# A change to a kernel

A Trainium2 kernel in raw Bass for eight cores. Each change is traced through the code before it is run; then its result is given, and at the end why.

## The inputs

From the reference program:

~~~python
D_MODEL = 1024
BATCH = 16
SEQ = 2048
DEPTH = 1
DEC_BATCH = 16
DEC_SEQ = 64
PAST_LEN = 4096
CHUNK = 64
N_MEM = 256
H_A = 8
DH_A = 64
BAND_CHUNKS = 8
WIN_A = BAND_CHUNKS * CHUNK
REL_CLIP = 128
H_B = 4
DH_B = 64
H_M = 4
DH_M = 128
D_A = H_A * DH_A
D_B = H_B * 2 * DH_B
D_M = H_M * DH_M
N_BRANCH = 3
D_IN = 3 * D_A + 3 * D_B + D_M + N_BRANCH * D_MODEL
D_FF = 2816
CONV_W = 3
Q_BLOCK = 128
EPS = 1e-6
NEG_INF = -1e30
def setup_inputs(seed: int = 0) -> dict:
    key = jax.random.key(seed)
    ks = iter(jax.random.split(key, 40))
    def nrm(shape, scale=1.0):
        return jax.random.normal(next(ks), shape, jnp.float32) * scale
    a_buf = min(WIN_A, PAST_LEN)
    return {
        "x_prompt": nrm((BATCH, SEQ, D_MODEL)),
        "x_sample": nrm((DEC_BATCH, DEC_SEQ, D_MODEL)),
        "mem_prompt": nrm((BATCH, N_MEM, D_MODEL)),
        "cache_a_k": nrm((DEPTH, DEC_BATCH, a_buf, H_A, DH_A)),
        "cache_a_v": nrm((DEPTH, DEC_BATCH, a_buf, H_A, DH_A)),
        "cache_b_k": nrm((DEPTH, DEC_BATCH, PAST_LEN, H_B, 2 * DH_B)),
        "cache_b_v": nrm((DEPTH, DEC_BATCH, PAST_LEN, H_B, 2 * DH_B)),
        "cache_mem_k": nrm((DEPTH, DEC_BATCH, N_MEM, H_M, DH_M)),
        "cache_mem_v": nrm((DEPTH, DEC_BATCH, N_MEM, H_M, DH_M)),
        "state_ffn_conv": nrm((DEPTH, DEC_BATCH, CONV_W - 1, D_FF)),
        "g_mix": 1.0 + nrm((DEPTH, D_MODEL), 0.02),
        "w_in": nrm((DEPTH, D_MODEL, D_IN), D_MODEL ** -0.5),
        "b_gate": nrm((DEPTH, N_BRANCH * D_MODEL), 0.02),
        "rel_bias": nrm((DEPTH, H_A, 2 * REL_CLIP + 1), 0.1),
        "lam_q": nrm((DEPTH, 2, DH_B), 0.1),
        "lam_k": nrm((DEPTH, 2, DH_B), 0.1),
        "g_sub": 1.0 + nrm((DEPTH, 2 * DH_B), 0.02),
        "g_mem": 1.0 + nrm((DEPTH, D_MODEL), 0.02),
        "w_mem_kv": nrm((DEPTH, D_MODEL, 2 * D_M), D_MODEL ** -0.5),
        "w_oa": nrm((DEPTH, D_A, D_MODEL), D_A ** -0.5),
        "w_ob": nrm((DEPTH, D_B, D_MODEL), D_B ** -0.5),
        "w_om": nrm((DEPTH, D_M, D_MODEL), D_M ** -0.5),
        "w_out": nrm((DEPTH, D_MODEL, D_MODEL), D_MODEL ** -0.5),
        "g_ffn": 1.0 + nrm((DEPTH, D_MODEL), 0.02),
        "w_up": nrm((DEPTH, D_MODEL, 2 * D_FF), D_MODEL ** -0.5),
        "w_conv": nrm((DEPTH, CONV_W, D_FF), CONV_W ** -0.5),
        "b_conv": nrm((DEPTH, D_FF), 0.02),
        "w_down": nrm((DEPTH, D_FF, D_MODEL), D_FF ** -0.5),
        "g_final": 1.0 + nrm((D_MODEL,), 0.02),
    }
~~~

## The kernel

This version passes the check below. Parts that the changes do not touch are left out, as marked.

~~~python
import numpy as np
from contextlib import ExitStack
import concourse.bass as bass
import concourse.mybir as mybir
from concourse.bass_utils import run_bass_kernel_spmd
F32 = mybir.dt.float32
BF16 = mybir.dt.bfloat16
AF = mybir.ActivationFunctionType
ALU = mybir.AluOpType
AX = mybir.AxisListType
D = 1024
KD = 8
SEQ = 2048
TS = 512
NSTEP = SEQ // TS
DFF = 2816
NFF = 22
LPAST = 4096
EPS = 1e-6
# ... lines 20 to 25 stand in the diff
        self.handle = handle
        self.count = 0
class Values:
# ... lines 29 to 39 left out
    def up(self, name, *events):
        s = self.sema(name)
        s.count += 1
        for ev in events:
            self.events[ev] = (name, s.count)
        return s.handle, 1
    def up_dma(self, name, *events):
        s = self.sema(name)
        s.count += 16
        for ev in events:
            self.events[ev] = (name, s.count)
        return s.handle, 16
# ... lines 52 to 54 left out
        return self.known is not None and event in self.known.events
# ... lines 56 to 68 left out
    def wait_ge(self, *event):
        if self.values.known is None:
            return
        name, value = self.values.known.events[event]
        if self.passed.get(name, 0) < value:
            self.passed[name] = value
            self.e.wait_ge(self.values.sema(name).handle, value)
def build_nc():
    known = None
    for _ in range(2):
# ... lines 79 to 84 left out
def program(nc, es, v):
    pe, act, dve, pool, sp = [Engine(e, v) for e in (nc.tensor, nc.scalar, nc.vector, nc.gpsimd, nc.sync)]
    def din(name, shape):
        return nc.dram_tensor(name, list(shape), F32, kind="ExternalInput").ap()
    def dout(name, shape):
        return nc.dram_tensor(name, list(shape), F32, kind="ExternalOutput").ap()
    def sb(name, shape, dt):
        return es.enter_context(nc.sbuf_tensor("s_" + name, list(shape), dt))
    xp = din("xp", [2, SEQ, D]); xs = din("xs", [2, 64, D]); memp = din("memp", [2, 256, D])
    cak = din("cak", [2, 512, 512]); cav = din("cav", [2, 512, 512])
# ... lines 95 to 103 stand in the diff
    relT_d = din("relT", [128, 8, 640]); rbfar_d = din("rbfar", [128, 8])
    ident_d = din("ident", [128, 128]); kmq_d = din("kmq", [128, 128])
    posB_d = din("posB", [128, 16]); posS_d = din("posS", [128, 33])
# ... lines 107 to 116 left out
    strip = sb("strip", [128, 8, 640], BF16)
# ... lines 118 to 123 left out
    gb = sb("gb", [128, 3, D], F32)
    kbT = sb("kbT", [128, 4, SEQ], BF16); vb = sb("vb", [128, 16, 4, 130], BF16)
# ... lines 126 to 129 left out
    U = sb("U", [128, NFF, TS], BF16)
    omT = sb("omT", [128, 4, TS], BF16)
    oaT, obT = U[:, 12:16, :], U[:, 16:20, :]
    ring = sb("ring", [128, NRING, RING_COLS], BF16)
# ... lines 134 to 136 left out
    wk = sb("wk", [128, 6, 512], F32)
    abuf = sb("abuf", [128, 3, 514], F32)
# ... lines 139 to 150 left out
    qmT = lambda h: U[:, 8 + h, :]
    SAMPLE = 8
    prompt = lambda n: n < SAMPLE
# ... lines 154 to 163 stand in the diff
            norms += [("mix", n + 1, i) for i in range(len(tiles(n + 1)))]
        norms += [("fin", n, i) for i in range(len(tiles(n)))]
        loads += [(n, ("in", g)) for _, g in PROJ] + [(n, ("mg", f)) for f in range(8)]
        loads += [(n, ("out", g)) for g in range(2)] + [(n, ("up", c)) for c in range(NFF // 2)]
# ... lines 168 to 202 stand in the diff
            pe.wait_ge("free", g - 7)
        return ps[g % 7]
# ... lines 205 to 215 left out
        kind, n, i = key[0], key[1], key[2]
# ... lines 217 to 222 left out
        return staged(key) and key[0] in ("tva", "tvb", "tmv")
# ... lines 224 to 240 left out
    def s_ahead(n, i):
        k = ahead_no[(n, i)]
        if k >= 3:
            pn, pi = ahead[k - 3]
            sp.wait_ge("xn", norm_no[("mix", pn, pi)])
        for f in (6, 7):
            sp.wait_ge("m", n - 1, f)
        if k % 3:
            sp.wait_ge("ffn", n - 1, NFF - 1)
        c0, tsz = tiles(n)[i]
        src = xp[n // 4, (n % 4) * TS + c0:(n % 4) * TS + c0 + tsz, :] if prompt(n) else xs[i, :, :]
        sp.e.dma_start(out=x_rows("mix", n, i)[0:tsz, :], in_=src).then_inc(*v.up_dma("ahead%d" % (k % 3), ("xin", "mix", n, i)))
# ... lines 253 to 255 left out
        if kind in ("mix", "mem"):
# ... lines 257 to 269 left out
    def a_hT(kind, n, i, c0, tsz):
        u = norm_no[(kind, n, i)]
        if by_act(i):
            act.wait_ge("tr", u)
            act.e.activation(out=hT[:, :, c0:c0 + tsz], in_=psT.rearrange("p (k c) -> p k c", k=KD)[:, :, 0:tsz],
                             func=AF.Copy).then_inc(*v.up("a_hT", ("hT", u), ("bank7", v.of("bank7", ("norm", u)))))
    def d_xn(kind, n, i, tsz):
        u = norm_no[(kind, n, i)]
        dve.wait_ge("rstd", u)
        dve.wait_ge("gain", kind, 0)
# ... lines 280 to 282 left out
        dve.e.scalar_tensor_tensor(out=xn[0:tsz, u % 2, :], in0=x_rows(kind, n, i)[0:tsz, :], scalar=stat[0:tsz, u % 32:u % 32 + 1],
                                   in1=gb[0:tsz, g, :], op0=ALU.mult, op1=ALU.mult).then_inc(*v.up("d_xn", ("xn", u)))
# ... lines 285 to 291 left out
        for i in range(4 if kind == "mem" else len(tiles(n))):
            pe.wait_ge("hT", norm_no[(kind, n, i)])
    def a_stage(key, bk, tsz, ncol, dst):
# ... lines 295 to 304 left out
        act.e.dma_start(out=dst, in_=stg[0:tsz, s % 3, 0:ncol]).then_inc(*v.up_dma("stored%d" % (s % 3), ("stored", s)))
# ... lines 306 to 315 left out
    def p_copy(key, dst, tsz):
        s = v.of("stg", key)
        pool.wait_ge("stg", s)
        pool.e.tensor_copy(out=dst, in_=stg[0:tsz, s % 3, :].rearrange("p (h d) -> p h d", h=dst.shape[1])).then_inc(*v.up("p_vcopy", ("vcopy", s), ("vrow", key)))
    def t_fm(key, wv, c0, K, rhs, ncols, kpart=128):
# ... lines 321 to 324 left out
    def t_tm(key, lhs, tsz, wv, ncol, K, waits=None):
        bk = begin(key)
        for k in range(K):
            if waits is not None:
                pe.wait_ge(*waits(k))
# ... lines 330 to 336 stand in the diff
        for i in range(4):
            t_norm("mem", 0, i, 128)
        t_wait_hT("mem", 0)
# ... lines 340 to 349 left out
        for i in range(4):
            v.number("stg", ("tmv", 0, i))
            t_tm(("tmv", 0, i), lambda k: hT[:, k, i * 128:(i + 1) * 128], 128, wv, 512, KD)
        t_slot_done(("mem", 0), ("mem", 1))
    def a_mem():
# ... lines 355 to 383 stand in the diff
            p_load_x(0, i)
        for i in range(4):
            p_copy(("tmv", 0, i), mv[:, i, :, 0:128], 128)
    def p_load_x(n, i):
        c0, tsz = tiles(n)[i]
        src = xp[n // 4, (n % 4) * TS + c0:(n % 4) * TS + c0 + tsz, :] if prompt(n) else xs[i, :, :]
        if n == 0:
            pool.wait_ge("xn", norm_no[("mem", 0, i)])
        else:
            pool.wait_ge("stored_y", n - 1, i)
        pool.e.dma_start(out=xt[0:tsz, i, :], in_=src).then_inc(*v.up_dma("xin%d" % i, ("xres", n, i), *([("xin", "mix", 0, i)] if n == 0 else [])))
# ... lines 395 to 404 left out
        if kind in ("tka", "tva"):
# ... lines 406 to 409 left out
        for kind, g in PROJ:
# ... lines 411 to 414 left out
    def t_proj(n):
        t_wait_hT("mix", n)
        for kind, g, fm, tm in proj_parts(n):
# ... lines 418 to 422 left out
            if tm:
                for i, (c0, tsz) in enumerate(tiles(n)):
                    key = ("t" + kind, n, i)
                    if staged(key):
                        v.number("stg", key)
                    t_tm(key, lambda k: hT[:, k, c0:c0 + tsz], tsz, wv, 512, KD)
# ... lines 429 to 434 stand in the diff
                    act.e.activation(out=fm_dst(kind, n, c), in_=bank((kind, n, c))[:, 0:ntok(n)], func=AF.Copy
                                     ).then_inc(*v.up("a_ev", ("ev", (kind, n, c)), freed((kind, n, c))))
            if tm:
                for i, (c0, tsz) in enumerate(tiles(n)):
# ... lines 439 to 441 left out
                    elif by_act(i):
                        act.wait_ge("full", key)
                        act.e.activation(out=va[:, (4 * n + i) % 8, :, 0:64], in_=bank(key).rearrange("p (h d) -> p h d", h=8), func=AF.Copy
# ... lines 445 to 450 stand in the diff
                    dve.e.tensor_copy(out=fm_dst(kind, n, c), in_=bank((kind, n, c))[:, 0:ntok(n)]
                                      ).then_inc(*v.up("d_ev", ("ev", (kind, n, c)), freed((kind, n, c))))
            if tm:
                for i, (c0, tsz) in enumerate(tiles(n)):
# ... lines 455 to 457 left out
                    elif not by_act(i):
                        dve.wait_ge("full", key)
# ... lines 460 to 466 stand in the diff
                if not pool_copies(key):
                    continue
                if prompt(n):
                    dst = va[:, (4 * n + i) % 8, :, 0:64] if kind == "va" else vb[:, (4 * n + i) % 16, :, 0:128]
                else:
                    dst = va[0:64, i, :, 0:64] if kind == "va" else vb[0:64, i, :, 0:128]
# ... lines 473 to 505 left out
    def t_qk(n, its, i):
        kind, h, kt, j, q0, q1, u, first, last = its[i]
# ... lines 508 to 510 left out
        if kind == "M":
            pe.wait_ge("ev", ("qm", n, h))
            for x in range(2):
                m = pe.e.matmul(ps[s + x][:, 0:TS], lhsT=mkT[:, h, (2 * (n // 4) + x) * 128:(2 * (n // 4) + x + 1) * 128], rhs=U[:, 8 + h, :], start=True, stop=True)
        else:
            if first:
                pe.wait_ge("ev", ("qa" if kind == "A" else "qb", n, h))
# ... lines 518 to 523 left out
        kind, h, kt, j, q0, q1, u, first, last = its[i]
# ... lines 525 to 540 left out
    def t_turn(n, u):
# ... lines 542 to 545 left out
            m = pe.e.transpose(out=psT[:, i * 128:(i + 1) * 128], in_=onorm[:, u % 2, i, :], identity=ident[:, :])
# ... lines 547 to 552 stand in the diff
                pe.wait_ge("ev", (kind, n, c))
        for kind in ("tva", "tvb"):
# ... lines 555 to 569 left out
    def a_exp(n, its, i):
        kind, h, kt, j, q0, q1, u, first, last = its[i]
# ... lines 572 to 585 left out
        c0, bias = (max(q0, 256), biasB0[:, 1, o:o + 1]) if h == 0 else (q0, biasB[:, h, o:o + 1])
        act.e.activation(out=p(c0, TS), in_=sc(c0, TS), func=AF.Exp, bias=bias, scale=0.125
                         ).then_inc(*v.up("a_exp", ("exp", n, i), *own))
    def a_attn(n):
        its = items(n)
        for i in range(len(its) + 5):
            if i < len(its):
                a_exp(n, its, i)
            for u in at(its, i, 4):
                if UNITS[u][0] == "B":
                    r = ssb[:, u % 2, :]
                    act.wait_ge("ssq_b", n, u)
                    act.e.activation(out=r, in_=r, func=AF.Ln, bias=EPS, scale=1.0 / 128.0).then_inc(*v.up("a_sq", ("lnsq_b", n, u)))
                    act.wait_ge("lnsq_b", n, u)
                    act.e.activation(out=r, in_=r, func=AF.Exp, scale=-0.5).then_inc(*v.up("a_sq", ("rsub", n, u)))
    def d_mask(n, its, i):
        kind, h, kt, j, q0, q1, u, first, last = its[i]
# ... lines 603 to 613 left out
    def d_norm(n, u):
        kind, h = UNITS[u]
        slot = u % 2
# ... lines 617 to 661 left out
    def d_attn(n):
# ... lines 663 to 665 left out
        for i in range(len(its) + 7):
# ... lines 667 to 676 left out
            for u in at(its, i, EMPTY):
                dve.wait_ge("turn", n, u)
                dst = oaT[:, u, :] if u < 4 else omT[:, u - 4, :] if u < 8 else obT[:, u - 8, :]
# ... lines 680 to 682 left out
        for i, (kind, h, kt, j, q0, q1, u, first, last) in enumerate(its):
# ... lines 684 to 695 left out
    def with_finish(its):
        ends = {i: it for i, it in enumerate(its) if it[8]}
        for i, it in enumerate(its):
            done = [ends[i - 2]] if i - 2 in ends else []
# ... lines 700 to 703 left out
        kind, h, m, mt, q0, q1, u, first, last = its[i]
# ... lines 705 to 709 left out
        kind, h, m, mt, q0, q1, u, first, last = its[i]
# ... lines 711 to 775 left out
        bb, kind, j = x
# ... lines 777 to 785 left out
    def a_kT(x):
        if by_act(k_no[x]):
            k_ready(act, x)
            dst, src = k_dst(x)
            act.e.activation(out=dst, in_=src, func=AF.Copy
                             ).then_inc(*v.up("a_kT", ("kT", k_no[x]), ("bank7", v.of("bank7", ("k", x)))))
    def d_kT(x):
        if not by_act(k_no[x]):
            k_ready(dve, x)
            dst, src = k_dst(x)
            dve.e.tensor_copy(out=dst, in_=src).then_inc(*v.up("d_kT", ("kT", k_no[x]), ("bank7", v.of("bank7", ("k", x)))))
    def p_kin(x):
        bb, kind, j = x
        q = k_no[x]
        src = {"A": cak, "B": cbk, "M": cmk}[kind][bb, j * 128:(j + 1) * 128, :]
# ... lines 801 to 811 left out
        src = {"A": cav, "B": cbv}[kind][bb, j * 128:(j + 1) * 128, :]
# ... lines 813 to 1004 left out
        for i, it, done in with_finish(its):
# ... lines 1006 to 1012 left out
        for i, it, done in with_finish(its):
# ... lines 1014 to 1021 left out
    def t_merge(n):
# ... lines 1023 to 1042 left out
        for cg in range(2):
            t_slot(n, ("out", cg))
        for i, (c0, tsz) in enumerate(tiles(n)):
            for cg in range(2):
                t_tm(("out", n, i, cg), lambda k: U[:, k, c0:c0 + tsz], tsz, so[cg], 512, KD, waits=lambda k: ("m", n, k))
            if i >= 2:
                t_norm("ffn", n, i - 2, tsz)
        for cg in range(2):
            t_slot_done(n, ("out", cg))
# ... lines 1052 to 1057 stand in the diff
                if f >= 2:
                    act.wait_ge("m", n, f - 2)
                elif prompt(n):
# ... lines 1061 to 1063 left out
                act.e.activation(out=wk[:, (f % 2) * 3 + bb, 0:c], in_=bank(key)[:, 0:c], func=AF.Sigmoid,
                                 bias=bg[:, bb * 8 + f:bb * 8 + f + 1]).then_inc(*v.up("a_gate", ("gate", n, f, bb), freed(key)))
# ... lines 1066 to 1077 stand in the diff
                r = xt[0:tsz, i, cg * 512:(cg + 1) * 512]
                dve.wait_ge("xres", n, i)
                dve.wait_ge("full", key)
                dve.e.tensor_tensor(out=r, in0=bank(key)[0:tsz, 0:512], in1=r, op=ALU.add
# ... lines 1082 to 1087 stand in the diff
        d_xn("ffn", n, last, tsz)
# ... lines 1089 to 1095 stand in the diff
            pool.e.tensor_tensor(out=g[0], in0=g[0], in1=g[1], op=ALU.add).then_inc(*v.up("p_m", ("m01", n, f)))
            pool.wait_ge("gmul", n, f, 2)
            pool.wait_ge("m01", n, f)
            pool.e.tensor_tensor(out=U[:, f, 0:c], in0=g[0], in1=g[2], op=ALU.add).then_inc(*v.up("p_m", ("m", n, f)))
# ... lines 1100 to 1102 left out
        for kind, cc in keys:
# ... lines 1104 to 1115 left out
    def t_ffn(n):
# ... lines 1117 to 1133 left out
        if last_t(n) or not prompt(n):
            for _, _, hb in segs(n):
# ... lines 1136 to 1138 left out
                pe.wait_ge("hist", n, NFF - 1, hb)
# ... lines 1140 to 1143 left out
        for cg in range(2):
            for part, (k0, k1) in enumerate(DN_K):
# ... lines 1146 to 1156 left out
                if part < 2:
                    m.then_inc(*v.up("pe_gemm", ("dn_part", n, cg, part)))
                t_slot_done(n, ("dn", cg, part))
                i = 3 * cg + part - 1
# ... lines 1161 to 1172 stand in the diff
                act.wait_ge("conv", n, c - 3)
                act.wait_ge("hist", n, c - 3, segs(n)[-1][2])
            elif n:
                act.wait_ge("conv", n - 1, NFF - 3 + (c - (NFF % 3)) % 3)
                act.wait_ge("hist", n - 1, NFF - 1, segs(n - 1)[-1][2])
# ... lines 1178 to 1184 left out
        if last_t(n) or not prompt(n):
            for _, _, hb in segs(n):
# ... lines 1187 to 1195 left out
                dst = (pconv[n // 4] if prompt(n) else sconv[hb]).rearrange("j (c p) -> c j p", p=128)
                act.e.dma_start(out=dst, in_=stg[0:NFF, s % 3, 0:256].rearrange("c (j p) -> c j p", j=2)
# ... lines 1198 to 1203 stand in the diff
        if nxt:
# ... lines 1205 to 1210 stand in the diff
            if c < 3:
# ... lines 1212 to 1229 left out
        def res2(cg):
            for i, (c0, tsz) in enumerate(tiles(n)):
                key = ("dn", n, cg, i)
                r = xt[0:tsz, i, cg * 512:(cg + 1) * 512]
                dve.wait_ge("full", key)
# ... lines 1235 to 1254 stand in the diff
                pool.wait_ge("conv", n, c - 3)
            elif n:
                pool.wait_ge("conv", n - 1, NFF - 3 + (c - (NFF % 3)) % 3)
# ... lines 1258 to 1265 left out
            for q0, m, hb in segs(n):
                a0 = q0 + 2 * hb
                pool.e.tensor_copy(out=ahist[:, hb, c, :], in_=abuf[:, s, a0 + m:a0 + m + 2]).then_inc(*v.up("p_hist", ("hist", n, c, hb)))
    def a_fin(n):
        for i, (c0, tsz) in enumerate(tiles(n)):
            a_stats("fin", n, i, tsz)
            act.wait_ge("yfin", n, i)
            dst = y_p[n // 4, (n % 4) * TS + c0:(n % 4) * TS + c0 + tsz, :] if prompt(n) else y_s[i, :, :]
            act.e.dma_start(out=dst, in_=xt[0:tsz, i, :]).then_inc(*v.up_dma("stored_y%d" % i, ("stored_y", n, i)))
    def d_fin(n):
        for i, (c0, tsz) in enumerate(tiles(n)):
            u = norm_no[("fin", n, i)]
            dve.wait_ge("rstd", u)
            dve.wait_ge("gain", "fin", 0)
            dve.e.scalar_tensor_tensor(out=xt[0:tsz, i, :], in0=xt[0:tsz, i, :], scalar=stat[0:tsz, u % 32:u % 32 + 1],
                                       in1=gb[0:tsz, 2, :], op0=ALU.mult, op1=ALU.mult).then_inc(*v.up("d_fin", ("yfin", n, i)))
    def p_fin(n):
# ... lines 1283 to 1319 stand in the diff
        dve.e.memset(ones[:], 1.0)
        dve.e.memset(onesf[:], 1.0)
        dve.wait_ge("const")
        dve.e.tensor_scalar(out=gsubs[:], in0=gsubs[:], scalar1=1.0 - LAM_INIT, scalar2=None, op0=ALU.mult)
        dve.e.tensor_scalar(out=gsubr[:], in0=gsubr[:], scalar1=1.0 - LAM_INIT, scalar2=None, op0=ALU.mult)
        dve.e.tensor_scalar(out=nrb[:], in0=rbfar[:], scalar1=-1.0, scalar2=None, op0=ALU.mult).then_inc(*v.up("d_set", ("nrb",)))
        dve.e.tensor_tensor(out=wk[:, 0, 0:128], in0=wk[:, 0, 0:128], in1=wk[:, 0, 128:256], op=ALU.mult).then_inc(*v.up("d_set", ("qk_lam",)))
        dve.wait_ge("qk_lam")
        dve.e.tensor_reduce(out=lams[:, 0:1], in_=wk[:, 0, 0:64], axis=AX.X, op=ALU.add)
        dve.e.tensor_reduce(out=lams[:, 1:2], in_=wk[:, 0, 64:128], axis=AX.X, op=ALU.add).then_inc(*v.up("d_set", ("lams",)))
        for h in range(4):
            dve.e.tensor_scalar(out=biasB[:, h, :], in0=wk[:, 1, 0:16], scalar1=SLOPES[h], scalar2=None, op0=ALU.mult)
            dve.e.tensor_scalar(out=biasS[:, h, :], in0=wk[:, 1, 16:49], scalar1=SLOPES[h], scalar2=None, op0=ALU.mult)
        for i in range(2):
            dve.e.tensor_scalar(out=biasB0[:, i, :], in0=wk[:, 1, 0:16], scalar1=SLOPES[0],
                                scalar2=SLOPES[0] * (128.0 if i == 0 else -128.0), op0=ALU.mult, op1=ALU.add)
        dve.e.tensor_scalar(out=wk[:, 0, 256:384], in0=wk[:, 0, 256:384], scalar1=0.0, scalar2=None, op0=ALU.max
                            ).then_inc(*v.up("d_set", ("kmq",)))
        dve.wait_ge("mc")
        for h in range(4):
            dve.e.memset(mcorr[64:128, h, 0:64], 0.0)
        dve.wait_ge("strip", 7)
        dve.e.memset(strip[64:128, :, 0:64], 0.0)
        dve.e.memset(strip[0:64, :, 576:640], 0.0)
        dve.wait_ge("elam")
        dve.e.tensor_tensor(out=nlam[:], in0=lams[:, 1:2], in1=lams[:, 0:1], op=ALU.subtract).then_inc(*v.up("d_set", ("nlam0",)))
        dve.wait_ge("nlam0")
        dve.e.tensor_scalar(out=nlam[:], in0=nlam[:], scalar1=-LAM_INIT, scalar2=None, op0=ALU.add).then_inc(*v.up("d_set", ("setup_d",)))
        dve.wait_ge("setup_d")
    def a_setup():
        act.wait_ge("lams")
        act.e.activation(out=lams[:], in_=lams[:], func=AF.Exp).then_inc(*v.up("a_set", ("elam",)))
        act.wait_ge("kmq")
        for h in range(4):
            x = act.e.activation(out=mcorr[:, h, :], in_=wk[:, 0, 256:384], func=AF.Exp, scale=-2.0 * SLOPES[h])
# ... lines 1355 to 1369 stand in the diff
                for i in range(4):
                    t_norm("mix", n, i, 128)
# ... lines 1372 to 1378 left out
                    t_sM(bb)
# ... lines 1380 to 1389 stand in the diff
            a_proj(n)
            if prompt(n):
# ... lines 1392 to 1397 left out
            a_merge(n)
# ... lines 1399 to 1408 stand in the diff
            d_proj(n)
            if prompt(n):
# ... lines 1411 to 1419 left out
    def gpsimd_program():
        p_setup()
        for n in range(9):
            if prompt(n) and n % 4 == 0:
                if n:
                    pool.wait_ge("full", ("cs", 3, 0))
                    pool.e.memset(ahist[:, 0, :, :], 0.0).then_inc(*v.up("p_set", ("hist0",)))
# ... lines 1427 to 1435 left out
            p_ffn(n)
            p_fin(n)
# ... lines 1438 to 1448 stand in the diff
                    s_ahead(n + 1, 0)
                if key == ("dn", 0, 2):
# ... lines 1451 to 1454 left out
            if (n, key) == (8, ("in", 5)):
                for i in range(2):
                    sp.e.dma_start(out=sa_k[i, 0:448, :], in_=cak[i, 64:512, :]).then_inc(*v.up_dma("stored_c", ("stored_c",)))
                    sp.e.dma_start(out=sa_v[i, 0:448, :], in_=cav[i, 64:512, :]).then_inc(*v.up_dma("stored_c", ("stored_c",)))
            if (n, key) == (8, ("in", 1)):
                sp.wait_ge("full", ("cs", 7, 0))
                sp.e.dma_start(out=ahist[:, :, :, :], in_=sconvT[:, :, :, :]).then_inc(*v.up_dma("hist_in", ("hist_in",)))
        for s in range(3):
            sp.wait_ge("stored", max(x for x in range(v.count("stg")) if x % 3 == s))
        for i in range(4):
            sp.wait_ge("stored_y", 8 if i < 2 else 7, i)
        sp.wait_ge("stored_c")
    tensor_program()
    scalar_program()
    vector_program()
# ... lines 1470 to 1475 stand in the diff
           w_up, w_conv, b_conv, w_down, g_final):
    f = lambda a: np.ascontiguousarray(np.asarray(a, dtype=np.float32))
# ... lines 1478 to 1480 left out
    g4 = f(np.stack([np.tile(np.asarray(g).reshape(1, D), (128, 1)) for g in (g_mix[0], g_mem[0], g_ffn[0], g_final)]))
    bgT = f(np.asarray(b_gate[0]).reshape(24, 128).T)
    wcT = f(np.asarray(w_conv[0]).reshape(3, NFF, 128).transpose(2, 1, 0))
    bcT = f(np.asarray(b_conv[0]).reshape(NFF, 128).T)
    gsub = f(np.asarray(g_sub[0]).reshape(128, 1))
    gsubr = f(np.tile(np.asarray(g_sub[0]).reshape(1, 128), (128, 1)))
    lamq = f(np.tile(np.asarray(lam_q[0]).reshape(1, 128), (128, 1)))
    lamk = f(np.tile(np.asarray(lam_k[0]).reshape(1, 128), (128, 1)))
    p_ = np.arange(128)[:, None]
    x_ = np.arange(640)[None, :]
    idx = np.clip(x_ - p_, -128, 128) + 128
    rb = np.asarray(rel_bias[0])
    relT = f(rb[:, idx].transpose(1, 0, 2))
    rbfar = f(np.tile(rb[:, 256].reshape(1, 8), (128, 1)))
    ident = np.eye(128, dtype=np.float32)
# ... lines 1496 to 1503 stand in the diff
        sl = slice(2 * c, 2 * c + 2)
        m = dict(shared)
# ... lines 1506 to 1524 left out
~~~

## The check

Each version is built for the chip and then run in the instruction-level simulator with its race detector on. The run must end, and the outputs must be finite and agree with the reference within bounds. A version can fail by a data race, a semaphore race, a deadlock, NaN or inf, wrong values, a read of memory that it has not written, or a refusal by the build. The simulator fills memory that was never written with NaN and refuses most reads of bytes that still belong to an earlier tile.

## Change 1, to the kernel above

~~~diff
--- before.py
+++ after.py
@@ -20,6 +20,10 @@
 LAM_INIT = 0.2
 NRING = 3
 RING_COLS = 4608
+DN_K = ((0, 8), (8, 16), (16, 22))
+PROJ = (("ka", 1), ("kb", 4), ("va", 2), ("vb", 5), ("qa", 0), ("qb", 3), ("qm", 6))
+SLOT_KEYS = [("mem", 0), ("mem", 1)] + [("in", g) for _, g in PROJ] + [("mg", f) for f in range(8)] + [("out", 0), ("out", 1)] \
+    + [("up", c) for c in range(NFF // 2)] + [("dn", cg, part) for cg in range(2) for part in range(3)]
 SLOPES = [2.0 ** (-8.0 * (h + 1) / 4.0) for h in range(4)]
 class Signal:
     def __init__(self, handle):
@@ -95,9 +99,7 @@
     cbk = din("cbk", [2, LPAST, 512]); cbv = din("cbv", [2, LPAST, 512])
     cmk = din("cmk", [2, 256, 512]); cmv = din("cmv", [2, 256, 512])
     sconvT = din("sconvT", [128, 2, NFF, 2])
-    w_in = din("w_in", [D, 6656]); w_mem = din("w_mem", [D, 1024])
-    w_oa = din("w_oa", [512, D]); w_ob = din("w_ob", [512, D]); w_om = din("w_om", [512, D])
-    w_out = din("w_out", [D, D]); w_up = din("w_up", [D, 2 * DFF]); w_down = din("w_down", [DFF, D])
+    wslots = din("wslots", [len(SLOT_KEYS), 128, RING_COLS])
     g4 = din("g4", [4, 128, D])
     bgT = din("bgT", [128, 24]); wcT = din("wcT", [128, NFF, 3]); bcT = din("bcT", [128, NFF])
     gsub = din("gsub", [128, 1]); gsubr_d = din("gsubr", [128, 128]); lamq = din("lamq", [128, 128]); lamk = din("lamk", [128, 128])
@@ -154,10 +156,8 @@
     ntok = lambda n: TS if prompt(n) else 128
     tiles = lambda n: [(i * 128, 128) for i in range(4)] if prompt(n) else [(0, 64), (64, 64)]
     last_t = lambda n: prompt(n) and n % 4 == 3
-    DN_K = ((0, 8), (8, 16), (16, 22))
     norms = [("mem", 0, i) for i in range(4)] + [("mix", 0, i) for i in range(4)]
     loads = [(("mem", 0), ("mem", 0)), (("mem", 0), ("mem", 1))]
-    PROJ = (("ka", 1), ("kb", 4), ("va", 2), ("vb", 5), ("qa", 0), ("qb", 3), ("qm", 6))
     for n in range(9):
         norms += [("ffn", n, i) for i in range(len(tiles(n)))]
         if n < SAMPLE:
@@ -168,35 +168,57 @@
         loads += [(n, ("dn", cg, part)) for cg in range(2) for part in range(3)]
     norm_no = {key: u for u, key in enumerate(norms)}
     load_no = {key: w for w, key in enumerate(loads)}
-    slot_keys = [key for _, key in loads[:36]]
-    slot_no = {key: i for i, key in enumerate(slot_keys)}
+    slot_no = {key: i for i, key in enumerate(SLOT_KEYS)}
     tr_before = lambda u: [w for w in range(u - 2, -1, -2) if norms[w][0] != "fin"][:1]
-    wscr = nc.dram_tensor("wscr", [len(slot_keys), 128, RING_COLS + 256], BF16, kind="Internal").ap()
-    def w_cols(W, c0, ncol):
-        return W.rearrange("(k p) c -> p k c", p=128)[:, :, c0:c0 + ncol]
-    w_down_v = w_down.rearrange("(k p) c -> p k c", p=128)
-    def slot_parts(key):
-        kind, i = key[:2]
-        if kind == "mem":
-            return [(0, KD, 512, w_cols(w_mem, i * 512, 512), 128, 512)]
-        if kind == "in":
-            return [(0, KD, 512, w_cols(w_in, i * 512, 512), 128, 512)]
-        if kind == "mg":
-            parts = [(512 * j, 4, 128, w_cols(w, i * 128, 128), 128, 128) for j, w in enumerate((w_oa, w_ob, w_om))]
-            return parts + [(1536 + bb * 128, KD, 128, w_cols(w_in, 3584 + bb * 1024 + i * 128, 128), 128, 384) for bb in range(3)]
-        if kind == "out":
-            return [(0, KD, 512, w_cols(w_out, i * 512, 512), 128, 512)]
-        if kind == "up":
-            return [(0, KD, 256, w_cols(w_up, i * 256, 256), 128, 256),
-                    (2048, KD, 256, w_cols(w_up, DFF + i * 256, 256), 128, 256)]
-        k0, k1 = DN_K[key[2]]
-        return [(0, k1 - k0, 512, w_down_v[:, k0:k1, i * 512:(i + 1) * 512], 128, 512)]
+    wscr = nc.dram_tensor("wscr", [len(SLOT_KEYS), 128, RING_COLS], BF16, kind="Internal").ap()
     def slot_cols(key):
         if key[0] == "dn":
             return 512 * (DN_K[key[2]][1] - DN_K[key[2]][0])
         return {"mem": 4096, "in": 4096, "mg": 4608, "out": 4096, "up": 4096}[key[0]]
     def wview(n, key, c0, K, ncol):
         return ring[:, load_no[(n, key)] % NRING, c0:c0 + K * ncol].rearrange("p (k c) -> p k c", k=K)
+    pieces = [(idx, c0, min(c0 + 1024, slot_cols(key))) for idx, key in enumerate(SLOT_KEYS) for c0 in range(0, slot_cols(key), 1024)]
+    piece_no = {(idx, c0): x for x, (idx, c0, c1) in enumerate(pieces)}
+    NHOME = 6
+    def home(x, ncol):
+        b, a = x % NHOME, ncol // 512
+        if b < 3:
+            f = vb[:, 4 + 4 * b:8 + 4 * b, :, :].rearrange("p t h d -> p (t h d)")[:, 0:2048].bitcast(F32)
+        elif b == 3:
+            f = va[:, 4:8, :, :].rearrange("p t h d -> p (t h d)")[:, 0:2048].bitcast(F32)
+        else:
+            return kbT[:, 2 * b - 8:2 * b - 8 + a, 512:1536].bitcast(F32)
+        return f[:, 0:ncol].rearrange("p (a c) -> p a c", a=a)
+    def cast_by_act(c0):
+        return (c0 // 1024) % 2 == 1
+    def cast_slot(e, by, w):
+        idx = w
+        if w >= len(SLOT_KEYS):
+            return
+        for x, (ix, c0, c1) in enumerate(pieces):
+            if ix != idx or cast_by_act(c0) != (by == "a"):
+                continue
+            e.wait_ge("landed", x)
+            if w >= NRING:
+                e.wait_ge("slot", w - NRING)
+                e.wait_ge("kept", w - NRING)
+            dst = ring[:, w % NRING, c0:c1].rearrange("p (a c) -> p a c", c=512)
+            if by == "a":
+                act.e.activation(out=dst, in_=home(x, c1 - c0), func=AF.Copy).then_inc(*v.up("a_cast", ("cast", x), ("cast_a", idx)))
+            else:
+                dve.e.tensor_copy(out=dst, in_=home(x, c1 - c0)).then_inc(*v.up("d_cast", ("cast", x), ("cast_d", idx)))
+    def s_pieces(idx):
+        for x, (ix, c0, c1) in enumerate(pieces):
+            if ix == idx:
+                if x >= NHOME:
+                    sp.wait_ge("cast", x - NHOME)
+                sp.e.dma_start(out=home(x, c1 - c0), in_=wslots[idx, :, c0:c1].rearrange("p (a c) -> p a c", c=512)
+                               ).then_inc(*v.up_dma("landed%d" % (x % NHOME), ("landed", x)))
+    def s_keep(idx):
+        c = slot_cols(SLOT_KEYS[idx])
+        for by in ("cast_a", "cast_d"):
+            sp.wait_ge(by, idx)
+        sp.e.dma_start(out=wscr[idx, :, 0:c], in_=ring[:, idx % NRING, 0:c]).then_inc(*v.up_dma("kept%d" % (idx % NRING), ("kept", idx)))
     def begin(key):
         g = v.number("gemm", key)
         if g >= 7:
@@ -330,7 +352,12 @@
             m = pe.e.matmul(bk[0:tsz, 0:ncol], lhsT=lhs(k), rhs=wv[:, k, 0:ncol], start=(k == 0), stop=(k == K - 1))
         m.then_inc(*v.up("pe_gemm", ("full", key)))
     def t_slot(n, key):
-        pe.wait_ge("ring", load_no[(n, key)])
+        w = load_no[(n, key)]
+        if w < len(SLOT_KEYS):
+            pe.wait_ge("cast_a", w)
+            pe.wait_ge("cast_d", w)
+        else:
+            pe.wait_ge("ring", w)
     def t_slot_done(n, key):
         v.also("pe_gemm", ("slot", load_no[(n, key)]))
     def t_mem():
@@ -355,29 +382,34 @@
         for i in range(4):
             a_stats("mem", 0, i, 128)
             a_hT("mem", 0, i, i * 128, 128)
+        cast_slot(act, "a", 2)
         for c in (0, 2):
             act.wait_ge("full", ("mk", 0, c))
             act.e.activation(out=mkT[:, c, :], in_=bank(("mk", 0, c))[:, :], func=AF.Copy
                              ).then_inc(*v.up("a_ev", ("ev", ("mk", 0, c)), freed(("mk", 0, c))))
         for kind, out in (("tmk", pm_k), ("tmv", pm_v)):
+            if kind == "tmv":
+                cast_slot(act, "a", 3)
             for i in range(4):
                 a_stage((kind, 0, i), bank((kind, 0, i)), 128, 512, out[i // 2, (i % 2) * 128:(i % 2 + 1) * 128, :])
     def d_mem():
         for i in range(4):
             d_xn("mem", 0, i, 128)
             d_hT("mem", 0, i, i * 128, 128)
+        cast_slot(dve, "d", 2)
         for c in (1, 3):
             dve.wait_ge("full", ("mk", 0, c))
             dve.e.tensor_copy(out=mkT[:, c, :], in_=bank(("mk", 0, c))[:, :]
                               ).then_inc(*v.up("d_ev", ("ev", ("mk", 0, c)), freed(("mk", 0, c))))
         for kind in ("tmk", "tmv"):
+            if kind == "tmv":
+                cast_slot(dve, "d", 3)
             for i in range(4):
                 d_stage((kind, 0, i), bank((kind, 0, i)), 128, 512)
     def p_mem():
         for i in range(4):
             pool.e.dma_start(out=xt[:, i, :], in_=memp[i // 2, (i % 2) * 128:(i % 2 + 1) * 128, :]
                              ).then_inc(*v.up_dma("xin%d" % i, ("xin", "mem", 0, i)))
-        p_cast(7)
         pool.wait_ge("xn", norm_no[("mem", 0, 3)])
         pool.e.dma_start(out=gb[:, 2, :], in_=g4[3, :, :]).then_inc(*v.up_dma("gain2", ("gain", "fin", 0)))
         for i in range(4):
@@ -429,6 +461,8 @@
             t_slot_done(n, ("in", g))
     def a_proj(n):
         for kind, g, fm, tm in proj_parts(n):
+            if n == 0:
+                cast_slot(act, "a", load_no[(0, ("in", g))] + 2)
             if fm:
                 for c in (0, 2):
                     act.wait_ge("full", (kind, n, c))
@@ -445,6 +479,8 @@
                                          ).then_inc(*v.up("a_ev", ("vrow", key), freed(key)))
     def d_proj(n):
         for kind, g, fm, tm in proj_parts(n):
+            if n == 0:
+                cast_slot(dve, "d", load_no[(0, ("in", g))] + 2)
             if fm:
                 for c in (1, 3):
                     dve.wait_ge("full", (kind, n, c))
@@ -460,7 +496,11 @@
                         dve.e.tensor_copy(out=va[:, (4 * n + i) % 8, :, 0:64], in_=bank(key).rearrange("p (h d) -> p h d", h=8)
                                           ).then_inc(*v.up("d_ev", ("vrow", key), freed(key)))
     def p_proj(n):
-        p_cast(14)
+        if n == 1:
+            pool.wait_ge("cast", len(pieces) - 1)
+            pool.wait_ge("cast", len(pieces) - 2)
+            pool.e.memset(va[:, 4:8, :, 64:65], 1.0)
+            pool.e.memset(vb[:, 4:16, :, 128:129], 1.0).then_inc(*v.up("p_set", ("ones_again",)))
         for kind in ("va", "vb"):
             for i, (c0, tsz) in enumerate(tiles(n)):
                 key = ("t" + kind, n, i)
@@ -547,6 +587,11 @@
         m.then_inc(*v.up("pe_turn", ("turn", n, u)))
     def t_attn(n):
         its = items(n)
+        if n == 0:
+            pe.wait_ge("setup_d")
+            pe.wait_ge("setup_p")
+        elif n == 1:
+            pe.wait_ge("ones_again")
         all_free()
         for kind in ("ka", "kb"):
             for c in range(4):
@@ -1052,6 +1097,8 @@
     def a_merge(n):
         c = ntok(n)
         for f in range(8):
+            if n == 0:
+                cast_slot(act, "a", load_no[(0, ("mg", f))] + 2)
             for bb in range(3):
                 key = ("gt", n, f, bb)
                 act.wait_ge("full", key)
@@ -1066,12 +1113,16 @@
     def d_merge(n):
         c = ntok(n)
         for f in range(8):
+            if n == 0:
+                cast_slot(dve, "d", load_no[(0, ("mg", f))] + 2)
             for bb, kind in enumerate(("oa", "ob", "om")):
                 key = (kind, n, f)
                 g = wk[:, (f % 2) * 3 + bb, 0:c]
                 dve.wait_ge("gate", n, f, bb)
                 dve.wait_ge("full", key)
                 dve.e.tensor_tensor(out=g, in0=bank(key)[:, 0:c], in1=g, op=ALU.mult).then_inc(*v.up("d_gate", ("gmul", n, f, bb), freed(key)))
+        if n == 0:
+            cast_slot(dve, "d", load_no[(0, ("up", 0))])
         for i, (c0, tsz) in enumerate(tiles(n)):
             for cg in range(2):
                 key = ("out", n, i, cg)
@@ -1082,6 +1133,8 @@
                                     ).then_inc(*v.up("d_res", ("res1", n, i, cg), freed(key)))
             if i:
                 d_xn("ffn", n, i - 1, tsz)
+        if n == 0:
+            cast_slot(dve, "d", load_no[(0, ("up", 1))])
         if prompt(n):
             d_hT("ffn", n, 1, *tiles(n)[1])
         last = len(tiles(n)) - 1
@@ -1089,7 +1142,6 @@
         d_hT("ffn", n, last, *tiles(n)[last])
     def p_merge(n):
         c = ntok(n)
-        p_cast(24)
         for f in range(8):
             g = [wk[:, (f % 2) * 3 + bb, 0:c] for bb in range(3)]
             pool.wait_ge("gmul", n, f, 1)
@@ -1161,12 +1213,18 @@
                 if 0 <= i < len(nxt):
                     t_norm("mix", n + 1, i, nxt[i][1])
     def a_ffn(n):
+        if n == 0:
+            cast_slot(act, "a", load_no[(0, ("up", 0))])
         for i, (c0, tsz) in enumerate(tiles(n)):
             a_stats("ffn", n, i, tsz)
+            if n == 0 and i == 3:
+                cast_slot(act, "a", load_no[(0, ("up", 1))])
             if i:
                 a_hT("ffn", n, i - 1, *tiles(n)[i - 1])
         a_hT("ffn", n, len(tiles(n)) - 1, *tiles(n)[-1])
         for c in range(NFF):
+            if n == 0 and c % 2 == 0:
+                cast_slot(act, "a", load_no[(0, ("up", c // 2))] + 2)
             key, s = ("ua", n, c), c % 3
             act.wait_ge("full", key)
             if c >= 3:
@@ -1198,6 +1256,8 @@
                                 ).then_inc(*v.up_dma("stored%d" % (s % 3), ("stored", s)))
         nxt = tiles(n + 1) if n < SAMPLE else []
         for i, (c0, tsz) in enumerate(nxt):
+            if n == 0:
+                cast_slot(act, "a", load_no[(0, ("dn", 0, 2))] + i)
             a_stats("mix", n + 1, i, tsz)
             if i:
                 a_hT("mix", n + 1, i - 1, *nxt[i - 1])
@@ -1205,6 +1265,8 @@
             a_hT("mix", n + 1, len(nxt) - 1, *nxt[-1])
     def d_ffn(n):
         for c in range(NFF):
+            if n == 0 and c % 2 == 0:
+                cast_slot(dve, "d", load_no[(0, ("up", c // 2))] + 2)
             s = c % 3
             dve.wait_ge("a", n, c)
             dve.wait_ge("head", n, c)
@@ -1235,20 +1297,25 @@
                 dve.e.tensor_tensor(out=r, in0=bank(key)[0:tsz, 0:512], in1=r, op=ALU.add
                                     ).then_inc(*v.up("d_res", ("res2", n, i, cg), freed(key)))
         for i in range(min(2, len(nxt))):
+            if n == 0:
+                cast_slot(dve, "d", load_no[(0, ("dn", 0, 2))] + i)
             d_xn("mix", n + 1, i, nxt[i][1])
         if nxt:
             d_hT("mix", n + 1, 0, *nxt[0])
             if len(nxt) > 2:
                 d_xn("mix", n + 1, 2, nxt[2][1])
+            if n == 0:
+                cast_slot(dve, "d", load_no[(0, ("dn", 0, 2))] + 2)
             d_hT("mix", n + 1, 1, *nxt[1])
         res2(0)
+        if n == 0:
+            cast_slot(dve, "d", load_no[(0, ("dn", 0, 2))] + 3)
         for i in range(2, len(nxt)):
             if i > 2:
                 d_xn("mix", n + 1, i, nxt[i][1])
             d_hT("mix", n + 1, i, *nxt[i])
         res2(1)
     def p_ffn(n):
-        p_cast(35)
         for c in range(NFF):
             s = c % 3
             if c >= 3:
@@ -1283,37 +1350,24 @@
         if n < 8:
             for i in range(len(tiles(n + 1))):
                 p_load_x(n + 1, i)
-    def p_cast(upto):
-        while p_cast.done < min(upto + 1, len(slot_keys)):
-            idx = p_cast.done
-            p_cast.done += 1
-            if idx >= 4:
-                pool.wait_ge("cast", idx - 4)
-            for c0, K, ncol, src, np_, cs in slot_parts(slot_keys[idx]):
-                dst = wscr[idx, 0:np_, c0:c0 + K * cs].rearrange("p (k c) -> p k c", k=K)[:, :, 0:ncol]
-                pool.e.dma_start(out=dst, in_=src).then_inc(*v.up_dma("cast%d" % (idx % 4), ("cast", idx)))
-    p_cast.done = 0
+    rel = U[:, 0:20, :].rearrange("p a c -> p (a c)").bitcast(F32).rearrange("p (h c) -> p h c", h=8)
     def s_setup():
+        sp.e.dma_start(out=gb[:, 2, :], in_=g4[1, :, :]).then_inc(*v.up_dma("gainm", ("gain", "mem", 0)))
+        s_pieces(0)
+        sp.e.dma_start(out=gb[:, 0, :], in_=g4[0, :, :]).then_inc(*v.up_dma("gain0", ("gain", "mix", 0)))
         for name, dst, src in (("identf", identf, ident_d[:, :]), ("rbfar", rbfar, rbfar_d[:, :]), ("bg", bg, bgT[:, :]),
                                ("wc", wc, wcT[:, :, :]), ("bc", bc, bcT[:, :]), ("gsub", gsubs, gsub[:, :]), ("gsubr", gsubr, gsubr_d[:, :]),
                                ("posB", wk[:, 1, 0:16], posB_d[:, :]), ("posS", wk[:, 1, 16:49], posS_d[:, :]),
                                ("lamq", wk[:, 0, 0:128], lamq[:, :]), ("lamk", wk[:, 0, 128:256], lamk[:, :]),
-                               ("kmq", wk[:, 0, 256:384], kmq_d[:, :]), ("mem", gb[:, 2, :], g4[1, :, :])):
-            out = dst if name in ("posB", "posS", "lamq", "lamk", "kmq", "mem") else dst[:]
-            sp.e.dma_start(out=out, in_=src).then_inc(*v.up_dma("const", ("const",), ("gain", "mem", 0)))
-        for h in range(8):
-            if h >= 4:
-                sp.wait_ge("strip", h - 4)
-            sp.e.dma_start(out=wk[:, 2 + h % 4, :], in_=relT_d[:, h, 0:512]).then_inc(*v.up_dma("rel%d" % (h % 4), ("rel", h)))
-            sp.e.dma_start(out=abuf[:, 0, (h % 4) * 128:(h % 4) * 128 + 128], in_=relT_d[:, h, 512:640]
-                           ).then_inc(*v.up_dma("rel%d" % (h % 4), ("rel", h)))
-        sp.e.dma_start(out=gb[:, 0, :], in_=g4[0, :, :]).then_inc(*v.up_dma("gain0", ("gain", "mix", 0)))
+                               ("kmq", wk[:, 0, 256:384], kmq_d[:, :])):
+            out = dst if name in ("posB", "posS", "lamq", "lamk", "kmq") else dst[:]
+            sp.e.dma_start(out=out, in_=src).then_inc(*v.up_dma("const", ("const",)))
+        sp.e.dma_start(out=rel, in_=relT_d[:, :, :]).then_inc(*v.up_dma("rel", ("rel",)))
         sp.e.dma_start(out=gb[:, 1, :], in_=g4[2, :, :]).then_inc(*v.up_dma("gain1", ("gain", "ffn", 0)))
     def p_setup():
         pool.e.dma_start(out=ident[:], in_=ident_d[:, :]).then_inc(*v.up_dma("ident", ("ident",)))
-        p_cast(5)
-        pool.e.memset(va[:, :, :, 64:65], 1.0)
-        pool.e.memset(vb[:, :, :, 128:129], 1.0)
+        pool.e.memset(va[:, 0:4, :, 64:65], 1.0)
+        pool.e.memset(vb[:, 0:4, :, 128:129], 1.0)
         pool.e.memset(mv[:, :, :, 128:129], 1.0)
         pool.e.memset(ahist[:, 0, :, :], 0.0).then_inc(*v.up("p_set", ("setup_p",)))
     def d_setup():
@@ -1355,15 +1409,11 @@
         x.then_inc(*v.up("a_set", ("mc",)))
         act.wait_ge("nrb")
         for h in range(8):
-            act.wait_ge("rel", h)
-            act.e.activation(out=strip[:, h, 0:512], in_=wk[:, 2 + h % 4, :], func=AF.Exp, bias=nrb[:, h:h + 1])
-            act.e.activation(out=strip[:, h, 512:640], in_=abuf[:, 0, (h % 4) * 128:(h % 4) * 128 + 128], func=AF.Exp, bias=nrb[:, h:h + 1]
+            act.wait_ge("rel")
+            act.e.activation(out=strip[:, h, :], in_=rel[:, h, :], func=AF.Exp, bias=nrb[:, h:h + 1]
                              ).then_inc(*v.up("a_set", ("strip", h)))
     def tensor_program():
         pe.wait_ge("ident")
-        pe.wait_ge("const")
-        pe.wait_ge("setup_d")
-        pe.wait_ge("setup_p")
         for n in range(9):
             if n == 0:
                 t_mem()
@@ -1380,10 +1430,12 @@
             t_merge(n)
             t_ffn(n)
     def scalar_program():
-        a_setup()
+        for w in range(2):
+            cast_slot(act, "a", w)
         for n in range(9):
             if n == 0:
                 a_mem()
+                a_setup()
                 for i, (c0, tsz) in enumerate(tiles(n)):
                     a_stats("mix", n, i, tsz)
                     a_hT("mix", n, i, c0, tsz)
@@ -1399,10 +1451,12 @@
             a_ffn(n)
             a_fin(n)
     def vector_program():
-        d_setup()
+        for w in range(2):
+            cast_slot(dve, "d", w)
         for n in range(9):
             if n == 0:
                 d_mem()
+                d_setup()
                 for i, (c0, tsz) in enumerate(tiles(n)):
                     d_xn("mix", n, i, tsz)
                     d_hT("mix", n, i, c0, tsz)
@@ -1438,11 +1492,20 @@
     def sync_program():
         s_setup()
         for w, (n, key) in enumerate(loads):
-            if w >= NRING:
+            idx, c = slot_no[key], slot_cols(key)
+            if w < len(SLOT_KEYS):
+                if w:
+                    s_pieces(idx)
+                if w >= 2:
+                    s_keep(idx - 2)
+            else:
+                if w < len(SLOT_KEYS) + 2:
+                    s_keep(w - 2)
+                if w < len(SLOT_KEYS) + NRING:
+                    sp.wait_ge("kept", w - NRING)
                 sp.wait_ge("slot", w - NRING)
-            idx, c = slot_no[key], slot_cols(key)
-            sp.wait_ge("cast", idx)
-            sp.e.dma_start(out=ring[:, w % NRING, 0:c], in_=wscr[idx, :, 0:c]).then_inc(*v.up_dma("ring%d" % (w % NRING), ("ring", w)))
+                sp.wait_ge("kept", idx)
+                sp.e.dma_start(out=ring[:, w % NRING, 0:c], in_=wscr[idx, :, 0:c]).then_inc(*v.up_dma("ring%d" % (w % NRING), ("ring", w)))
             if n != ("mem", 0) and n < SAMPLE:
                 nxt = len(tiles(n + 1))
                 if key == ("up", 4) and ahead_no[(n + 1, 0)] % 3 == 0:
@@ -1470,6 +1533,26 @@
     gpsimd_program()
     sync_program()
 _CACHE = {}
+def lay_slots(w_in, w_mem, w_oa, w_ob, w_om, w_out, w_up, w_down):
+    def cols(W, c0, c1, k0=0, k1=None):
+        W = np.asarray(W, dtype=np.float32)
+        W = W[k0 * 128:W.shape[0] if k1 is None else k1 * 128, c0:c1]
+        return W.reshape(-1, 128, c1 - c0).transpose(1, 0, 2)
+    out = np.zeros((len(SLOT_KEYS), 128, RING_COLS), dtype=np.float32)
+    for idx, key in enumerate(SLOT_KEYS):
+        kind, i = key[:2]
+        if kind in ("mem", "in", "out"):
+            parts = [cols({"mem": w_mem, "in": w_in, "out": w_out}[kind], i * 512, (i + 1) * 512)]
+        elif kind == "mg":
+            parts = [cols(W, i * 128, (i + 1) * 128) for W in (w_oa, w_ob, w_om)]
+            parts.append(np.concatenate([cols(w_in, c0, c0 + 128) for c0 in (3584 + i * 128, 4608 + i * 128, 5632 + i * 128)], axis=2))
+        elif kind == "up":
+            parts = [cols(w_up, i * 256, (i + 1) * 256), cols(w_up, DFF + i * 256, DFF + (i + 1) * 256)]
+        else:
+            parts = [cols(w_down, i * 512, (i + 1) * 512, *DN_K[key[2]])]
+        flat = np.concatenate([x.reshape(128, -1) for x in parts], axis=1)
+        out[idx, :, 0:flat.shape[1]] = flat
+    return out
 def kernel(x_prompt, x_sample, mem_prompt, cache_a_k, cache_a_v, cache_b_k, cache_b_v,
            cache_mem_k, cache_mem_v, state_ffn_conv, g_mix, w_in, b_gate, rel_bias,
            lam_q, lam_k, g_sub, g_mem, w_mem_kv, w_oa, w_ob, w_om, w_out, g_ffn,
@@ -1496,8 +1579,7 @@
     kmq = f(p_ - np.arange(128)[None, :])
     posB = f(128.0 * (np.arange(16)[None, :] - 12) + p_ - 256.0)
     posS = f(128.0 * (np.arange(33)[None, :] - 32) + p_)
-    shared = dict(w_in=f(w_in[0]), w_mem=f(w_mem_kv[0]), w_oa=f(w_oa[0]), w_ob=f(w_ob[0]), w_om=f(w_om[0]),
-                  w_out=f(w_out[0]), w_up=f(w_up[0]), w_down=f(w_down[0]), g4=g4, bgT=bgT, wcT=wcT, bcT=bcT,
+    shared = dict(wslots=lay_slots(w_in[0], w_mem_kv[0], w_oa[0], w_ob[0], w_om[0], w_out[0], w_up[0], w_down[0]), g4=g4, bgT=bgT, wcT=wcT, bcT=bcT,
                   gsub=gsub, gsubr=gsubr, lamq=lamq, lamk=lamk, relT=relT, rbfar=rbfar, ident=ident, kmq=kmq, posB=posB, posS=posS)
     in_maps = []
     for c in range(8):
~~~

### Trace

1. Hunks in order.
- Constants: `DN_K`, `PROJ` and `SLOT_KEYS` move to module level.
- Inputs: the separate weight tensors become `wslots` [36, 128, 4608] fp32; `wscr` narrows to 4608 columns.
- New helpers: `pieces`, `home`, `cast_slot`, `s_pieces`, `s_keep`. Buffers are `vb` tiles 4..15, `va` tiles 4..7, `kbT` columns 512..1535 and the ring. Semaphores are `landed0..5`, `a_cast`, `d_cast`, `kept0..2`.
- `t_slot`: the first 36 slots wait on both casts.
- mem, proj, merge and ffn: casts inserted on ACT and DVE for n=0.
- `p_cast` is gone; `p_proj` at n=1 restores the ones columns.
- `t_attn`: takes the setup waits removed from the tensor program.
- Setup: `rel` now lives in `U`, `a_setup`/`d_setup` run after mem, and gain semaphores are split.
- Sync loop and host packing are rewritten.

2. Slot numbering. `SLOT_KEYS` gives mem 0-1, in 2-8 in `PROJ` order, mg 9-16, out 17-18, up 19-29, dn 30-35. `loads` starts in that same order, so load w and slot index w agree below 36. `tr_before` and the rest are untouched.

3. Shapes of `home`. A full piece has 1024 fp32 values, 4096 bytes. Four `vb` tiles hold 4·4·130 = 2080 bf16, and 2048 are taken; `b`=0,1,2 gives tiles 4-7, 8-11, 12-15. For `b`=4 and 5, `kbT[:, 0:2, 512:1536]` and `kbT[:, 2:4, 512:1536]` bitcast to [128, 2, 512]. The `va` rows have at least 65 columns, so four tiles hold at least 2080. Slot widths are 4096, 4608 and 3072, all multiples of 512; mg's last piece has a=1 and every view matches `c=512`. Vector tile 4 begins 4160 bytes into `vb`, a multiple of 4. The six homes are disjoint.

4. Operand rules. Loads into homes are fp32 to fp32 and `s_keep` is bf16 to bf16. The Trainium skill says a casting DMA must come from GpSimd; the SP queue carries no cast here, and the cast itself is done by ACT Copy and DVE `tensor_copy` in SBUF. `ident` still casts on the pool queue.

5. Could a home be overwritten early? `sp.wait_ge("cast", x - NHOME)` closes that. Piece 6 waits for cast 0; a slot has at most five pieces, so no slot waits on its own casts. Each `landed` semaphore has one piece in flight, because a new one starts only after the cast that waited for the old. That also meets the skill's warning about two DMAs sharing one semaphore.

6. Could the ring be overwritten early? A cast of w waits `slot` w-3 and `kept` w-3. PE waits `cast_a` and `cast_d`, each recorded at the last piece of its engine. Each slot has pieces 0 and 1, so both events exist. At w=36, SP waits kept 33 and slot 33; at w=37 it keeps 35 first; at w=38 it waits kept 35. Reloads also wait `kept` for their own idx, so `wscr` is written before read.

7. Deadlock, first trips. `s_setup` loads slot 0. SP step 1 needs casts of slot 0, which head both streams. Step 2 loads slot 2 and keeps 0. Cast 2 needs no slot. Cast 3 needs slot 0 and kept 0, and sits after the tmk evacuations on both engines, so slot 0's gemms can drain. Cast 4, at the ka part, needs slot 1 and kept 1 (SP step 3). Step 3's pieces need only slot 2's first two casts, already issued.

8. Middle. At part w the cast of w+2 needs slot w-1, whose evacuations precede it on both engines, and kept w-1, issued at SP step w+1, whose pieces need casts of slot w. For mg, a slot following a five-piece slot needs that slot's p0..p3; these come one part earlier. Closed.

9. Out to up. Cast 19 needs mg slot 16. Cast 20 needs slot 17, marked at the last `out` gemm. Before that gemm PE runs `t_norm("ffn", 0, 0)`, which needs xn 0: DVE issues it at i=1, and its rstd comes from ACT after cast 19. Cast 20 on DVE follows the residual loop, and on ACT follows `a_stats` 3, which needs that same gemm anyway. No cycle. Cast 21 at c=0 needs slot 18, marked at the same gemm.

10. Last trips. Casts 30 and 31 fall at c=18 and 20. Cast 32 needs slot 29. Cast 33 needs slot 30, 34 needs 31, 35 needs 32. PE runs `t_norm` 0 after part (0,1) and `t_norm` 1 after (0,2), so slot 31 is marked before the first transpose. Does DVE `d_xn` 2, which stands before its cast 34, wait on something behind it? Its rstd follows ACT's cast 34, whose odd pieces need slot 33 p0 and p1 at the latest, cast earlier. Slot 35's third piece needs slot 34 p0 on DVE, which comes before DVE's cast 35. Those orders are acyclic.

11. SP's own stops: `s_ahead` waits m 6, 7 and, for some k, ffn 21. At step 32 slot 32's pieces and keep 30 are issued before it. ffn 21 needs casts only up to 29, and ACT and DVE pass casts 30 and 31 with landed 31 and kept 28 already issued. A wait on xn of tile 0 would need cast 32, also satisfied by issued work. Lines 1451 to 1454 are left out.

12. Homes meeting step 1 data. Step n=0 writes `kbT` 0..511 and tiles 0..3. At n=1 writers wait `full` from PE, and PE had waited both casts of slot 35 first, so all cast reads precede. Pool's memset waits the last two pieces: slot 35 has c0=0, 1024, 2048, so the last is DVE's and the one before is ACT's. Both engines run in order, so every earlier cast is covered. PE waits `ones_again` in `t_attn(1)`.

13. Setup. `rel` is 8·640 fp32 = 20480 bytes, equal to 20 rows of `U`. ACT reads it; DVE waits `strip` 7 before going on to projection writes of `U`, and ACT's own wait `full` from PE, whose gemms need the `hT` that DVE writes after that wait. `identf`, `bg` and biases loaded under `const` reach the others through DVE: `lams` to ACT, `setup_d` to PE, then qk results to ACT. `nrb`, `kmq`, `mc`, `elam` alternate between ACT and DVE after both finish mem, without a cycle. `gain mem` has its own semaphore. The ones in tiles 0..3 and `mv` come under `setup_p`, waited by PE. Mem statistics now precede setup while constants sit in `wk`; the scratch in lines 257 to 269 is left out.

14. Host packing. mg: three 512-column blocks, then 8·384 with bb inside each k, starts 3584, 4608, 5632 plus 128i, the same as the removed `slot_parts`. up and dn match as well.

15. Weighing. No printed line gives a fault. The riskiest access is the borrowed `va`/`vb`/`kbT` bytes at the turn to n=1, closed by `pe.wait_ge("cast_a", w)` with `cast_d` and by pool's two cast waits. What remains is the unseen statistics scratch and the dense wait graph. The forecast is a pass.

Verdict before the run: it passes the check (chance of passing: 83 in 100).

### Result

The version passed the check. It also gave the right result on a Trainium2 chip.

## Why change 1 passed

A near version deadlocked:

~~~text
DeadlockException: Deadlock detected!
simulate(): machine quiescent with 5 timeline(s) still parked — deadlock:
  Core 0: DVE waits for PL, PL waits for DVE.
  Core 0: DVE is stuck at I-27410 (EventSemaphore, just before kernel.py:305): m_gain2 (Sem175) is 16 and must be >= 32. PL I-33797 (DMACopy, kernel.py:414) would add 16, but comes 1 instruction after I-33796, where PL is stuck.
  Core 0: PL is stuck at I-33796 (EventSemaphore, just before kernel.py:414): m_d_xn (Sem101) is 0 and must be >= 4. DVE I-27411 (TensorScalarPtr, kernel.py:305) would add 1, but comes 1 instruction after I-27410, where DVE is stuck; 71 more instructions would add to it.
[cut]
~~~

From that version to this one:

~~~diff
--- before.py
+++ after.py
@@ -1134,4 +1134,6 @@
             if i:
                 d_xn("ffn", n, i - 1, tsz)
+        if n == 0:
+            cast_slot(dve, "d", load_no[(0, ("up", 1))])
         if prompt(n):
             d_hT("ffn", n, 1, *tiles(n)[1])
@@ -1216,9 +1218,9 @@
         for i, (c0, tsz) in enumerate(tiles(n)):
             a_stats("ffn", n, i, tsz)
+            if n == 0 and i == 3:
+                cast_slot(act, "a", load_no[(0, ("up", 1))])
             if i:
                 a_hT("ffn", n, i - 1, *tiles(n)[i - 1])
         a_hT("ffn", n, len(tiles(n)) - 1, *tiles(n)[-1])
-        if n == 0:
-            cast_slot(act, "a", load_no[(0, ("up", 1))])
         for c in range(NFF):
             if n == 0 and c % 2 == 0:
@@ -1263,6 +1265,4 @@
             a_hT("mix", n + 1, len(nxt) - 1, *nxt[-1])
     def d_ffn(n):
-        if n == 0:
-            cast_slot(dve, "d", load_no[(0, ("up", 1))])
         for c in range(NFF):
             if n == 0 and c % 2 == 0:
@@ -1353,5 +1353,5 @@
     rel = U[:, 0:20, :].rearrange("p a c -> p (a c)").bitcast(F32).rearrange("p (h c) -> p h c", h=8)
     def s_setup():
-        sp.e.dma_start(out=gb[:, 2, :], in_=g4[1, :, :]).then_inc(*v.up_dma("gain2", ("gain", "mem", 0)))
+        sp.e.dma_start(out=gb[:, 2, :], in_=g4[1, :, :]).then_inc(*v.up_dma("gainm", ("gain", "mem", 0)))
         s_pieces(0)
         sp.e.dma_start(out=gb[:, 0, :], in_=g4[0, :, :]).then_inc(*v.up_dma("gain0", ("gain", "mix", 0)))
~~~

The near version broke at the gain row `gb[:, 2, :]`, which holds the `mem` gain first and the `fin` gain later. `up_dma` gives each event the semaphore's running count in the order in which the code is traced, and `gpsimd_program()` is traced before `sync_program()`.

In the near version both loads used "gain2". Pool's `fin` load, traced first, took 16, and the sync queue's `mem` load took 32. At run time the `mem` load lands first and brings the semaphore to 16. DVE's `dve.wait_ge("gain", kind, 0)` for `mem` still wants 32. The missing 16 is Pool's load, which stands behind `pool.wait_ge("xn", norm_no[("mem", 0, 3)])`, the message's `m_d_xn` >= 4, and DVE cannot produce that.

The line that keeps this version out of that deadlock is `v.up_dma("gainm", ("gain", "mem", 0))`, which gives `mem` its own count of 16. The rule comes from the code, and the message's values confirm it.

The near version also placed the casts of `("up", 1)` later. The message does not reach them, and their effect alone is not run.

The borrowed bytes at n=1 are ordered by PE's cast waits and Pool's waits on the last two pieces.

The trace in hindsight. The forecast was right. Step 13 met the deciding place with "`gain mem` has its own semaphore", but gave no reason: it did not say that trace order would give a shared semaphore's 32 to `mem`. Step 15 ranked the borrowed bytes as riskiest instead.

One count is short: step 7 says that SP step 3's pieces need only slot 2's first two casts, but pieces 12 to 15 wait for casts 6 to 9, and casts 6 and 7 are slot 1's last two. Those stand earlier in the same two streams, so its conclusion holds. Recounted: 36 slots (2+7+8+2+11+6), 20480 bytes for `rel` and for 20 rows of `U`, home distance 6 against at most five pieces, and last pieces of slot 35 by ACT and then DVE.

Steps 11 and 13 leave lines open, and step 4's casting `ident` rests on an unprinted dtype. The pass settles the doubts about the statistics scratch and the wait graph in the simulator. The correct chip result is one run.

To carry over. When a builder assigns semaphore counts in trace order and two queues increment one semaphore, compare that order with the order of the increments at run time, above all where one queue's increment waits on work that needs the other's.
